# A change to a kernel

A Trainium2 kernel in Tile. Each change is traced through the code before it is run; then its result is given, and at the end why.

## The inputs

From the reference program:

~~~python
D_MODEL = 1024
BATCH = 1
SEQ = 1024
DEPTH = 1
SSM_HEADS = 16
SSM_HEAD_DIM = 64
SSM_WIDTH = SSM_HEADS * SSM_HEAD_DIM
SSM_GROUPS = 2
SSM_STATE = 128
CONV_WIDTH = 4
CHUNK = 128
CONV_DIM = SSM_WIDTH + 2 * SSM_GROUPS * SSM_STATE
ATT_HEADS = 16
ATT_HEAD_DIM = 64
ATT_WIDTH = ATT_HEADS * ATT_HEAD_DIM
Q_BLOCK = 128
MIX_WIDTH = SSM_WIDTH + ATT_WIDTH
D_FF = 4 * D_MODEL
SPLITS = [SSM_WIDTH,
          SSM_WIDTH + CONV_DIM,
          SSM_WIDTH + CONV_DIM + SSM_HEADS,
          SSM_WIDTH + CONV_DIM + SSM_HEADS + ATT_WIDTH,
          SSM_WIDTH + CONV_DIM + SSM_HEADS + 2 * ATT_WIDTH,
          SSM_WIDTH + CONV_DIM + SSM_HEADS + 3 * ATT_WIDTH]
IN_COLS = SPLITS[-1] + ATT_HEADS
DEEPNORM_ALPHA = (2.0 * DEPTH) ** 0.25
DEEPNORM_BETA = (8.0 * DEPTH) ** -0.25
LN_EPS = 1e-5
RMS_EPS = 1e-5
kernel_name = "hymba_ssd_fox_deepnorm_adaln"
_drawn_inputs = setup_inputs
def setup_inputs(seed: int = 0) -> dict:
    key = jax.random.key(seed)
    ks = jax.random.split(key, 24)
    f32 = jnp.float32
    nrm = lambda k, shape, s: jax.random.normal(k, shape, f32) * s
    dt0 = jnp.exp(jax.random.uniform(ks[6], (DEPTH, SSM_HEADS), f32,
                                     np.log(1e-3).astype(np.float32), np.log(1e-1).astype(np.float32)))
    return {
        "x": nrm(ks[0], (BATCH, SEQ, D_MODEL), 1.0),
        "c": nrm(ks[1], (BATCH, D_MODEL), 1.0),
        "w_ada": nrm(ks[2], (DEPTH, D_MODEL, 6 * D_MODEL), 0.5 * D_MODEL ** -0.5),
        "b_ada": nrm(ks[3], (DEPTH, 6 * D_MODEL), 0.01),
        "w_in": nrm(ks[4], (DEPTH, D_MODEL, IN_COLS), D_MODEL ** -0.5),
        "conv_w": nrm(ks[5], (DEPTH, CONV_WIDTH, CONV_DIM), CONV_WIDTH ** -0.5),
        "conv_b": nrm(ks[7], (DEPTH, CONV_DIM), 0.01),
        "dt_bias": dt0 + jnp.log(-jnp.expm1(-dt0)),
        "a_log": jnp.log(jax.random.uniform(ks[8], (DEPTH, SSM_HEADS), f32, 1.0, 16.0)),
        "d_skip": 1.0 + nrm(ks[9], (DEPTH, SSM_HEADS), 0.1),
        "ssm_norm_w": 1.0 + nrm(ks[10], (DEPTH, SSM_WIDTH), 0.05),
        "f_bias": jax.random.uniform(ks[11], (DEPTH, ATT_HEADS), f32, 1.0, 4.0),
        "attn_norm_w": 1.0 + nrm(ks[12], (DEPTH, ATT_WIDTH), 0.05),
        "w_out": nrm(ks[13], (DEPTH, MIX_WIDTH, D_MODEL), DEEPNORM_BETA * MIX_WIDTH ** -0.5),
        "ln1_g": 1.0 + nrm(ks[14], (DEPTH, D_MODEL), 0.05),
        "ln1_b": nrm(ks[15], (DEPTH, D_MODEL), 0.01),
        "w_ff_in": nrm(ks[16], (DEPTH, D_MODEL, D_FF), D_MODEL ** -0.5),
        "w_ff_out": nrm(ks[17], (DEPTH, D_FF, D_MODEL), DEEPNORM_BETA * D_FF ** -0.5),
        "ln2_g": 1.0 + nrm(ks[18], (DEPTH, D_MODEL), 0.05),
        "ln2_b": nrm(ks[19], (DEPTH, D_MODEL), 0.01),
    }
def setup_inputs(seed=0):
    import zlib
    import numpy as np
    out = dict(_drawn_inputs(seed))
    spreads = {}
    factors = {'b_ada': 3.593,
     'conv_b': 8.0,
     'ssm_norm_w': 3.402,
     'attn_norm_w': 3.369,
     'ln1_b': 5.587,
     'ln2_b': 5.694}
    for name, (base, spread) in spreads.items():
        noise = np.random.default_rng([zlib.crc32(name.encode()), seed]).standard_normal(out[name].shape)
        drawn = base * np.exp(spread * noise) if base else spread * noise
        out[name] = __import__('jax').numpy.asarray(drawn.astype(out[name].dtype))
    for name, factor in factors.items():
        out[name] = (out[name] * factor).astype(out[name].dtype)
    return out
~~~

## The kernel

This version passes the check below.

~~~python
from contextlib import ExitStack, contextmanager
import concourse.bass as bass
import concourse.tile as tile
from concourse import mybir
from concourse.masks import make_identity
from concourse._compat import with_exitstack
F32 = mybir.dt.float32
F32R = mybir.dt.float32r
BF16 = mybir.dt.bfloat16
AF = mybir.ActivationFunctionType
ALU = mybir.AluOpType
PSUM = bass.MemoryType.PSUM
DRAM = bass.MemoryType.DRAM
P = 128
D = 1024
T = 1024
KT = D // P
TB = T // P
NH = 16
NPAIR = 8
NF = 32
ALPHA = 2.0 ** 0.25
LN_EPS = 1e-5
RMS_EPS = 1e-5
NEG = -1.0e30
TAPS = None
@with_exitstack
def layer_kernel(ctx, tc, x, xT, c, w_ada, b_ada_t, b_ada, w_in, w_dtf, conv_w, conv_b, dtf_bias,
                 a_log, d_skip, norm_w, w_out, ln1_t, ln_rows, w1, w2, out):
    nc = tc.nc
    def tap(name, t):
        if TAPS is not None and name in TAPS:
            shape = list(t.shape)
            o = nc.dram_tensor(f"tap_{name}", shape, F32, kind="ExternalOutput").ap()
            nc.sync.dma_start(out=o, in_=t)
    cst = ctx.enter_context(tc.tile_pool(name="cst", bufs=1))
    sb = ctx.enter_context(tc.tile_pool(name="sb", bufs=1))
    sm = ctx.enter_context(tc.tile_pool(name="sm", bufs=4))
    ps = ctx.enter_context(tc.tile_pool(name="ps", bufs=1, space=PSUM))
    dr = ctx.enter_context(tc.tile_pool(name="dr", bufs=1, space=DRAM))
    SLOTS = {"hx": 8, "qk": 8, "v": 4, "w": 3, "raw": 2, "P": 5, "pt": 4, "cum": 2, "misc": 3}
    def T4(tag, name, dt=F32, shape=(P, 1024)):
        return sb.tile(list(shape), dt, name=name, tag=tag, bufs=SLOTS[tag])
    def R4(tag, name, shape=(P, 1024)):
        return T4(tag, name, F32R, shape)
    PB = {"mm": 1, "S": 2, "t": 2, "o": 1}
    def PT(tag, name, shape=(P, 512), dt=F32):
        return ps.tile(list(shape), dt, name=name, tag=tag, bufs=PB[tag])
    def mm(o, l, r, start, stop):
        nc.tensor.matmul(o, l, r, start=start, stop=stop)
    def load(o, i):
        return nc.sync.dma_start(out=o, in_=i)
    store = load
    @contextmanager
    def after(ins):
        with tc.issue_after(ins.ins):
            yield
    def split(raw, hi, lo, hi_eng="pool", scale=None, lo_eng="dve"):
        if scale is None:
            if hi_eng == "pool":
                nc.gpsimd.tensor_scalar(hi, raw, 1.0, 1.0, op0=ALU.mult, op1=ALU.mult)
            elif hi_eng == "act":
                nc.scalar.copy(hi, raw)
            else:
                nc.vector.tensor_copy(hi, raw)
            eng = nc.vector if lo_eng == "dve" else nc.gpsimd
            eng.tensor_tensor(lo, raw, hi.bitcast(F32), op=ALU.subtract)
        else:
            nc.scalar.activation(hi, raw, AF.Copy, scale=scale)
            nc.vector.scalar_tensor_tensor(lo, raw, scale, hi.bitcast(F32), op0=ALU.mult, op1=ALU.subtract)
    identf = cst.tile([P, P], F32, name="identf")
    make_identity(nc, identf)
    identb = cst.tile([P, P], BF16, name="identb")
    nc.vector.tensor_copy(identb, identf)
    ones = cst.tile([P, P], F32, name="ones")
    nc.vector.memset(ones, 1.0)
    tri = cst.tile([P, P], F32, name="tri")
    nc.gpsimd.affine_select(tri, ones, pattern=[[1, P]], compare_op=ALU.is_ge, fill=0.0, base=0,
                            channel_multiplier=-1)
    maskf = cst.tile([P, P], F32, name="maskf")
    nc.vector.memset(maskf, 0.0)
    nc.gpsimd.affine_select(maskf, maskf, pattern=[[-1, P]], compare_op=ALU.is_ge, fill=NEG, base=0,
                            channel_multiplier=1)
    maskb = cst.tile([P, P], BF16, name="maskb")
    nc.vector.tensor_copy(maskb, maskf)
    mhalf = cst.tile([P, 8], F32, name="mhalf")
    nc.vector.memset(mhalf, -0.5)
    sgn = cst.tile([P, 32], F32, name="sgn")
    nc.vector.memset(sgn[:, :16], 1.0)
    nc.vector.memset(sgn[:, 16:], -1.0)
    c_sb = cst.tile([P, KT], F32, name="c_sb")
    load(c_sb, c)
    c_act = cst.tile([P, KT], F32, name="c_act")
    nc.scalar.activation(c_act, c_sb, AF.Silu)
    b_t = cst.tile([P, 48], F32, name="b_t")
    load(b_t, b_ada_t)
    SH1, SC1, G1, SH2, SC2, G2 = range(6)
    mod_t = cst.tile([P, 6, KT], F32, name="mod_t")
    def ada_sum(sec, j, tag, name):
        raw = T4(tag, "raw_ada", shape=(P, KT, P))
        load(raw, w_ada[sec * 8 + j])
        nc.gpsimd.tensor_tensor(raw, raw, c_act.unsqueeze(2).broadcast_to([P, KT, P]), op=ALU.mult)
        red = sb.tile([P, P], F32, name="ada_red", tag="q2", bufs=4)
        nc.vector.tensor_reduce(red, raw.rearrange("p k c -> p c k"), axis=mybir.AxisListType.X, op=ALU.add)
        return red
    hT = []
    ADA_TAGS = ["P"] * 5 + ["pt"] * 4 + ["cum"] * 2 + ["P"] * 5
    def h_tile(j):
        pst = PT("t", "ada_ps", (P, 2))
        mm(pst[:, 0:1], ada_sum(SC1, j, ADA_TAGS[2 * j], "r"), ones[:, 0:1], True, True)
        mm(pst[:, 1:2], ada_sum(SH1, j, ADA_TAGS[2 * j + 1], "r"), ones[:, 0:1], True, True)
        nc.vector.scalar_tensor_tensor(mod_t[:, SC1, j:j + 1], pst[:, 0:1], 1.0, b_t[:, 8 + j:9 + j],
                                       op0=ALU.add, op1=ALU.add)
        nc.vector.tensor_tensor(mod_t[:, SH1, j:j + 1], pst[:, 1:2], b_t[:, j:j + 1], op=ALU.add)
        xt = T4("v", "xt")
        load(xt, xT[j * P:(j + 1) * P, :])
        nc.scalar.activation(xt, xt, AF.Identity, scale=mod_t[:, SC1, j:j + 1], bias=mod_t[:, SH1, j:j + 1])
        t = sb.tile([P, 2, T], F32R, name="h_hl", tag="hx", bufs=SLOTS["hx"])
        split(xt, t[:, 0, :], t[:, 1, :], "act")
        hT.append((t[:, 0, :], t[:, 1, :]))
    g_rows = {}
    gsum = {}
    def ada_rest(sec, j):
        red = ada_sum(sec, j, "raw", "r")
        yield
        pst = PT("mm", "adar_ps", (P, P))
        if sec in (G1, G2):
            mm(pst, ones, red, True, True)
            if j == 0:
                gsum[sec] = dr.tile([P, 1024], F32, name=f"grow{sec}")
            g = sb.tile([P, P], F32, name="ada_g", tag="q2", bufs=4)
            nc.vector.tensor_copy(g, pst)
            load(gsum[sec][:, j * P:(j + 1) * P], g)
        else:
            mm(pst[:, 0:1], red, ones[:, 0:1], True, True)
            nc.vector.tensor_tensor(mod_t[:, sec, j:j + 1], pst[:, 0:1], b_t[:, sec * 8 + j:sec * 8 + j + 1], op=ALU.add)
    rest = [(s, j) for s in (SC2, SH2, G2, G1) for j in range(8)]
    pend = []
    def ada_some(n):
        for g in pend:
            next(g, None)
        pend.clear()
        for _ in range(min(n, len(rest))):
            g = ada_rest(*rest.pop(0))
            next(g)
            pend.append(g)
    def w_prep(src, hi_eng="pool", tag="w"):
        raw = T4("raw", "raw_w", shape=(P, KT, P))
        ld = load(raw, src)
        w = []
        for kh in range(2):
            t = R4(tag, "w_hl", (P, 2, 4, P))
            split(raw[:, kh * 4:kh * 4 + 4, :], t[:, 0], t[:, 1], hi_eng)
            w.append(t)
        return w, ld
    def wk_(w, k):
        return w[k // 4][:, 0, k % 4, :], w[k // 4][:, 1, k % 4, :]
    def proj(w, half, M=P, o=None, tag="mm", ks=range(KT)):
        if o is None:
            o = PT(tag, "mm_ps")
        ts = slice(half * 512, half * 512 + 512)
        for k in ks:
            whi, wlo = wk_(w, k)
            mm(o[:M], whi, hT[k][0][:, ts], k == 0, False)
            mm(o[:M], whi, hT[k][1][:, ts], False, False)
            mm(o[:M], wlo, hT[k][0][:, ts], False, k == KT - 1)
        return o
    h_tile(0)
    cw = cst.tile([P, 12, 4], F32, name="cw")
    load(cw, conv_w)
    cb_ = cst.tile([P, 12], F32, name="cb_")
    load(cb_, conv_b)
    dsk = cst.tile([P, 8], F32, name="dsk")
    load(dsk, d_skip)
    nw = cst.tile([P, 16], F32, name="nw")
    load(nw, norm_w)
    l1t = cst.tile([P, 16], F32, name="l1t")
    load(l1t, ln1_t)
    dtfb = cst.tile([P, 32], F32, name="dtfb")
    load(dtfb, dtf_bias.partition_broadcast(P))
    alog = cst.tile([P, 16], F32, name="alog")
    load(alog, a_log.partition_broadcast(P))
    dtf_w = T4("misc", "dtf_w", shape=(P, KT, 32))
    load(dtf_w, w_dtf)
    dtf_t = R4("misc", "dtf_hl", (P, 2, KT, 32))
    split(dtf_w, dtf_t[:, 0], dtf_t[:, 1], "dve")
    ZI, XI, QI, KI, VI = 0, 8, 20, 28, 36
    w_first = [w_prep(w_in[XI + 8], "dve")[0]]
    for j in range(1, KT):
        h_tile(j)
    dtf_raw = T4("misc", "dtf_raw")
    for half in range(2):
        o = proj([dtf_t[:, :, 0:4, :], dtf_t[:, :, 4:8, :]], half, 32, tag=("mm", "o")[half])
        nc.vector.tensor_copy(dtf_raw[:32, half * 512:half * 512 + 512], o[:32])
    tp = PT("t", "t_ps", (P, 8, 32))
    for b in range(TB):
        nc.tensor.transpose(tp[:, b, :], dtf_raw[:32, b * P:(b + 1) * P], identf[:32, :32])
    dtn = cst.tile([P, 8, 32], F32, name="dtn")
    nc.vector.tensor_tensor(dtn, tp, dtfb.unsqueeze(1).broadcast_to([P, 8, 32]), op=ALU.add)
    nc.vector.tensor_tensor(dtn, dtn, sgn.unsqueeze(1).broadcast_to([P, 8, 32]), op=ALU.mult)
    wk = T4("misc", "wk", shape=(P, 4, 256))
    u, s_, s2, q_ = (wk[:, i, :] for i in range(4))
    av = dtn.rearrange("p a b -> p (a b)")
    nc.vector.scalar_tensor_tensor(u, av, -1.0, av, op0=ALU.mult, op1=ALU.min)
    nc.scalar.activation(u, u, AF.Exp)
    nc.vector.tensor_scalar(s_, u, 2.0, None, op0=ALU.add)
    nc.vector.reciprocal(s_, s_)
    nc.vector.tensor_tensor(s_, s_, u, op=ALU.mult)
    nc.vector.tensor_tensor(s2, s_, s_, op=ALU.mult)
    nc.vector.tensor_scalar(q_, s2, 1.0 / 15.0, None, op0=ALU.mult)
    for n in (13, 11, 9, 7, 5, 3):
        nc.vector.scalar_tensor_tensor(q_, q_, 1.0 / n, s2, op0=ALU.add, op1=ALU.mult)
    nc.vector.scalar_tensor_tensor(q_, q_, 1.0, s_, op0=ALU.add, op1=ALU.mult)
    nc.vector.tensor_scalar(u, av, 0.0, None, op0=ALU.max)
    nc.vector.scalar_tensor_tensor(av, q_, 2.0, u, op0=ALU.mult, op1=ALU.add)
    an = cst.tile([P, 16], F32, name="an")
    nc.scalar.activation(an, alog, AF.Exp)
    al = cst.tile([P, 8, 32], F32, name="al")
    nc.vector.tensor_scalar(an, an, -1.0, None, op0=ALU.mult)
    nc.vector.tensor_tensor(al[:, :, :16], dtn[:, :, :16], an.unsqueeze(1).broadcast_to([P, 8, 16]), op=ALU.mult)
    nc.vector.tensor_copy(al[:, :, 16:], dtn[:, :, 16:])
    csp = PT("t", "cs_ps", (P, 8, 32))
    mm(csp.rearrange("p a b -> p (a b)"), tri, al.rearrange("p a b -> p (a b)"), True, True)
    ttp = PT("o", "tt_ps", (P, 8, 32))
    mm(ttp.rearrange("p a b -> p (a b)"), ones, al.rearrange("p a b -> p (a b)"), True, True)
    cs = cst.tile([P, 8, 32], F32, name="cs")
    tot = cst.tile([P, 8, 32], F32, name="tot")
    nc.vector.tensor_copy(tot, ttp)
    nc.vector.tensor_copy(cs, csp)
    off = cst.tile([P, 8, 16], F32, name="off")
    nc.vector.tensor_copy(off[:, 0, :], tot[:, 0, 16:])
    for b in range(1, 7):
        nc.vector.tensor_tensor(off[:, b, :], off[:, b - 1, :], tot[:, b, 16:], op=ALU.add)
    nc.vector.tensor_tensor(cs[:, 1:, 16:], cs[:, 1:, 16:], off[:, 0:7, :], op=ALU.add)
    dte = cst.tile([P, 8, 16], F32, name="dte")
    nc.vector.tensor_tensor(dte, tot[:, :, :16], cs[:, :, :16], op=ALU.subtract)
    nc.scalar.activation(dte, dte, AF.Exp)
    etot = cst.tile([P, 8, 16], F32, name="etot")
    nc.scalar.activation(etot, tot[:, :, :16], AF.Exp)
    rows = T4("misc", "rows")
    for hb in range(2):
        rp = PT("t", "r_ps")
        for b in range(4):
            nc.tensor.transpose(rp[:32, b * P:(b + 1) * P], cs[:, hb * 4 + b, :], identf)
        nc.vector.tensor_copy(rows[:32, hb * 512:hb * 512 + 512], rp[:32])
    rowd = dr.tile([32, T], F32, name="rowd")
    load(rowd, rows[:32])
    def conv_tile(i, utag, atag, w=None, pst=None):
        if w is None:
            w, _ = w_prep(w_in[XI + i])
        u = T4(utag, "conv_u")
        a = T4(atag, "conv_a")
        for half in range(2):
            hs = slice(half * 512, half * 512 + 512)
            o = proj(w, half, o=None if pst is None else pst[:, hs], tag=("mm", "o")[half])
            nc.scalar.copy(u[:, hs], o)
            nc.scalar.activation(a[:, hs], o, AF.Identity, bias=cb_[:, i:i + 1], scale=cw[:, i, 3:4])
        for tapi in (2, 1, 0):
            s = 3 - tapi
            nc.vector.scalar_tensor_tensor(a[:, s:], u[:, :T - s], cw[:, i, tapi:tapi + 1], a[:, s:],
                                           op0=ALU.mult, op1=ALU.add)
        nc.scalar.activation(a, a, AF.Silu)
        return a
    def z_tile(i):
        w, _ = w_prep(w_in[ZI + i])
        z = T4("qk", "z_s")
        for half in range(2):
            o = proj(w, half, tag=("mm", "o")[half])
            nc.scalar.activation(z[:, half * 512:half * 512 + 512], o, AF.Silu)
        return z
    persist = ["P", "P", "P", "P", "P", "pt"]
    CT, BN, CBM = [], [], []
    def group_prep(g):
        wb = w_first[0] if g == 0 else None
        bT = conv_tile(8 + g, "qk", "qk", wb, PT("S", "b_ps", (P, 1024)) if g == 0 else None)
        cT = conv_tile(10 + g, "qk", persist[3 * g], None, PT("S", "c_ps", (P, 1024)) if g == 0 else None)
        bn = T4(persist[3 * g + 1], "b_nat", shape=(P, 8, P))
        cbm = T4(persist[3 * g + 2], "cbm", shape=(P, 8, P))
        btp = PT("S", "s2_ps", (P, 8, P))
        for b in range(8):
            nc.tensor.transpose(btp[:, b, :], bT[:, b * P:(b + 1) * P], identf)
        nc.scalar.copy(bn, btp)
        cbp = PT("S", "s2_ps", (P, 8, P))
        for b in range(8):
            mm(cbp[:, b, :], bT[:, b * P:(b + 1) * P], cT[:, b * P:(b + 1) * P], True, True)
        nc.vector.tensor_tensor(cbm, cbp, tri.unsqueeze(1).broadcast_to([P, 8, P]), op=ALU.mult)
        CT.append(cT)
        BN.append(bn)
        CBM.append(cbm)
    yd = dr.tile([16, P, T], F32, name="yd")
    def ssd(p, xs, z):
        g = p // 4
        h0 = 2 * p
        xp = PT("S", "s2_ps", (P, 8, P))
        for b in range(8):
            nc.tensor.transpose(xp[:, b, :], xs[:, b * P:(b + 1) * P], identf)
        xc = T4("qk", "xc", shape=(P, 8, 2, 64))
        xd = T4("qk", "xd", shape=(P, 8, 2, 64))
        nc.vector.tensor_tensor(xc, xp.rearrange("p c (h d) -> p c h d", h=2),
                                dtn[:, :, h0:h0 + 2].unsqueeze(3).broadcast_to([P, 8, 2, 64]), op=ALU.mult)
        nc.gpsimd.tensor_tensor(xd, xc, dte[:, :, h0:h0 + 2].unsqueeze(3).broadcast_to([P, 8, 2, 64]), op=ALU.mult)
        stp = PT("S", "s2_ps", (P, 8, P))
        for b in range(7):
            mm(stp[:, b, :], BN[g][:, b, :], xd[:, b, :, :].rearrange("p h d -> p (h d)"), True, True)
        pv = T4("pt", "prev", shape=(P, 8, P))
        nc.vector.memset(pv[:, 0, :], 0.0)
        for b in range(7):
            for h in range(2):
                hs = slice(h * 64, h * 64 + 64)
                nc.vector.scalar_tensor_tensor(pv[:, b + 1, hs], pv[:, b, hs], etot[:, b, h0 + h:h0 + h + 1],
                                               stp[:, b, hs], op0=ALU.mult, op1=ALU.add)
        ea = T4("misc", "ea")
        for h in range(2):
            load(ea[h * 64:h * 64 + 64, :], rowd[h0 + h:h0 + h + 1, :].broadcast_to([64, T]))
        nc.scalar.activation(ea, ea, AF.Exp)
        ydg = PT("S", "s2_ps", (P, 8, P))
        for h in range(2):
            ar = T4("cum", "arow", shape=(P, 8, P))
            load(ar.rearrange("p c l -> p (c l)"), rowd[h0 + h:h0 + h + 1, :].broadcast_to([P, T]))
            sc = T4("v", "scores", shape=(P, 8, P))
            nc.gpsimd.tensor_tensor(sc, ar, cs[:, :, h0 + h:h0 + h + 1].broadcast_to([P, 8, P]), op=ALU.subtract)
            nc.vector.tensor_scalar(sc, sc, 0.0, None, op0=ALU.min)
            nc.scalar.activation(sc, sc, AF.Exp)
            nc.vector.tensor_tensor(sc, sc, CBM[g], op=ALU.mult)
            for b in range(8):
                mm(ydg[h * 64:h * 64 + 64, b, :], xc[:, b, h, :], sc[:, b, :], True, True)
        yo = PT("S", "s2_ps", (P, 8, P))
        for b in range(8):
            mm(yo[:, b, :], pv[:, b, :], CT[g][:, b * P:(b + 1) * P], True, True)
        nc.vector.tensor_tensor(ea, yo.rearrange("p c d -> p (c d)"), ea, op=ALU.mult)
        nc.vector.tensor_tensor(ea, ydg.rearrange("p c d -> p (c d)"), ea, op=ALU.add)
        nc.vector.scalar_tensor_tensor(ea, xs, dsk[:, p:p + 1], ea, op0=ALU.mult, op1=ALU.add)
        if p == 0:
            tap("ssdy0", ea)
        nc.vector.tensor_tensor(ea, ea, z, op=ALU.mult)
        store(yd[p], ea)
    group_prep(0)
    xz = [(conv_tile(0, "qk", "qk"), z_tile(0))]
    for p in range(NPAIR):
        wn = w_prep(w_in[XI + p + 1])[0] if p + 1 < NPAIR else None
        ssd(p, *xz[p])
        if p + 1 < NPAIR:
            xz.append((conv_tile(p + 1, "qk", "qk", wn), z_tile(p + 1)))
        if p == 1:
            group_prep(1)
        ada_some(2)
    marks = {}
    def qkv(p, st):
        ws = [w_prep(w_in[QI + p])]
        for n, idx, scale in (("q", KI + p, 0.125), ("k", VI + p, 1.0), ("v", None, None)):
            w, _ = ws[-1]
            if idx is not None:
                ws.append(w_prep(w_in[idx]))
                marks["w"] = ws[-1][1]
                st[n] = ts = [R4("qk", f"{n}_st") for _ in range(2)]
            else:
                vT = T4("misc", "vT")
                st["v"] = []
            for half in range(2):
                hs = slice(half * 512, half * 512 + 512)
                o = PT("mm" if p or half else "o", "mm_ps")
                proj(w, half, o=o, ks=range(0, 4))
                yield
                proj(w, half, o=o, ks=range(4, 8))
                if idx is not None:
                    e = sm.tile([P, 512], F32, name="qk_e", tag="o_half", bufs=2)
                    nc.scalar.activation(e, o, AF.Copy, scale=scale)
                    for h in range(2):
                        mine = slice(h * 64, h * 64 + 64)
                        other = slice(64 - h * 64, 128 - h * 64)
                        t = ts[h]
                        nc.gpsimd.tensor_scalar(t[mine, hs], e[mine, :], 1.0, 1.0, op0=ALU.mult, op1=ALU.mult)
                        nc.vector.tensor_tensor(t[other, hs], e[mine, :], t[mine, hs].bitcast(F32), op=ALU.subtract)
                else:
                    nc.scalar.copy(vT[:, hs], o)
                yield
        for half in range(2):
            vt = R4("v", "v_s", (P, 4, 2, P))
            o = PT("t", "t_ps", (P, 4, 2, 64))
            for b in range(4):
                nc.tensor.transpose(o[:, b, :, :].rearrange("p h d -> p (h d)"),
                                    vT[:, (half * 4 + b) * P:(half * 4 + b + 1) * P], identf)
            nc.scalar.copy(vt[:, :, :, 0:64], o)
            nc.vector.tensor_tensor(vt[:, :, :, 64:128], o, vt[:, :, :, 0:64].bitcast(F32), op=ALU.subtract)
            st["v"].append(vt)
            yield
    def probs(st, h, g, cum):
        q1, k = st["q"][h], st["k"][h]
        q2 = st["q2"].pop((h, g))
        out = []
        for i in range(2):
            tb = 2 * g + i
            W = (tb + 1) * P
            if g >= 2:
                sp = PT("S", "s_ps", (P, 1024))
                pt = T4("P", "probs")[:, :W]
            elif i == 0:
                sp2 = PT("S", "s_ps", (P, 1024))
                pt2 = T4("P", "probs")
                sp, pt = sp2, pt2[:, :W]
            else:
                sp, pt = sp2[:, 512:], pt2[:, W - P:2 * W - P]
            for s0 in range(0, W, 512):
                s1 = min(W, s0 + 512)
                last = s1 == W
                mm(sp[:, s0:s1], q1[:, tb * P:(tb + 1) * P], k[:, s0:s1], True, False)
                mm(sp[:, s0:s1], q2[:, i * P:(i + 1) * P], k[:, s0:s1], False, not last)
                if last:
                    mm(sp[:, tb * P:W], identb, maskb, False, True)
            m = sm.tile([P, 4], F32, name="m", tag="m", bufs=6)
            nc.vector.tensor_tensor_reduce(out=pt, in0=sp[:, :W], in1=cum[:, :W], op0=ALU.add,
                                           op1=ALU.max, scale=1.0, scalar=-3.0e38, accum_out=m[:, 0:1])
            nc.vector.tensor_scalar(m[:, 1:2], m[:, 0:1], -1.0, None, op0=ALU.mult)
            nc.scalar.activation(pt, pt, AF.Exp, bias=m[:, 1:2], scale=1.0, accum_out=m[:, 2:3])
            nc.vector.reciprocal(m[:, 3:4], m[:, 2:3])
            nc.gpsimd.tensor_scalar(pt, pt, m[:, 3:4], 1.0, op0=ALU.mult, op1=ALU.mult)
            out.append(pt)
        return out
    def swap(st, h, g):
        q1 = st["q"][h]
        t0 = 2 * g * P
        q2 = sb.tile([P, 256], F32R, name="q2", tag="q2", bufs=4)
        store(q2[0:64, :].bitcast(F32), q1[64:128, t0:t0 + 256].bitcast(F32))
        store(q2[64:128, :].bitcast(F32), q1[0:64, t0:t0 + 256].bitcast(F32))
        st.setdefault("q2", {})[h, g] = q2
    def weigh(st, h, g, pts, og):
        for cc in range(g + 1):
            last = cc == g
            n = 384 if last else 512
            tp = PT("t", "t_ps")
            blocks = [(0, 0, 0), (0, 1, 128)] + ([(1, 1, 256)] if last else [(1, 0, 256), (1, 1, 384)])
            for sbi, ti, at in blocks:
                s = 2 * cc + sbi
                nc.tensor.transpose(tp[:, at:at + P], pts[ti][:, s * P:(s + 1) * P], identf)
            hl = R4("pt", "pt_hl", (P, 2, 512))
            nc.scalar.copy(hl[:, 0, :n], tp[:, :n])
            nc.vector.tensor_tensor(hl[:, 1, :n], tp[:, :n], hl[:, 0, :n].bitcast(F32), op=ALU.subtract)
            for sbi in range(2):
                s = 2 * cc + sbi
                lv = st["v"][s // 4][:, s % 4, h, :]
                for e in range(2):
                    if last and sbi == 1:
                        mm(og[:, 128:256], lv, hl[:, e, 256:384], False, e == 1)
                    else:
                        mm(og, lv, hl[:, e, sbi * 256:sbi * 256 + 256], cc == 0 and sbi == 0 and e == 0, False)
    def finish(p, g, o, yT):
        gs = slice(g * 256, g * 256 + 256)
        for h in range(2):
            mine = slice(h * 64, h * 64 + 64)
            other = slice(64 - h * 64, 128 - h * 64)
            ot = sm.tile([P, 256], F32, name="o_half", tag="o_2", bufs=2)
            nc.scalar.copy(ot[mine, :], o[other, h, :])
            nc.vector.tensor_tensor(yT[mine, gs], o[mine, h, :], ot[mine, :], op=ALU.add)
        if g == 3:
            if p == 0:
                tap("yatt0", yT)
            ld = store(yd[8 + p], yT)
            if p == NPAIR - 1:
                marks["last"] = ld
    def mod_row(sec, tag, name):
        g = T4(tag, name)
        bb = T4("v", "b_row")
        load(g, gsum[sec])
        load(bb, b_ada[sec * 1024:(sec + 1) * 1024].unsqueeze(0).broadcast_to([P, 1024]))
        nc.vector.scalar_tensor_tensor(g, g, 1.0, bb, op0=ALU.add, op1=ALU.add)
        return g
    def row(i, tag, name):
        r = T4(tag, name) if tag != "hx" else sb.tile([P, 1024], F32, name=name, tag="hx", bufs=SLOTS["hx"])
        load(r, ln_rows[i:i + 1, :].broadcast_to([P, 1024]))
        return r
    def wout_prep(k, tag):
        raw = T4("raw", "raw_o")
        load(raw, w_out[k * P:(k + 1) * P, :])
        if tag == "hx":
            t = sb.tile([P, 2, 1024], F32R, name="wo_hl", tag="hx", bufs=SLOTS["hx"])
            hi, lo = t[:, 0, :], t[:, 1, :]
        else:
            hi = R4(tag, "wo_hi")
            lo = R4(tag, "wo_lo")
        if k % 2:
            nc.gpsimd.tensor_scalar(raw, raw, nw[:, k:k + 1], 1.0, op0=ALU.mult, op1=ALU.mult)
            split(raw, hi, lo, "act", lo_eng="pool")
        else:
            split(raw, hi, lo, scale=nw[:, k:k + 1])
        return hi, lo
    def y_block(part, tb, rtag):
        raw = T4(rtag, "y_raw", shape=(P, KT, P))
        with after(marks["last"] if "last" in marks else marks["w"]):
            marks["y", part, tb] = load(raw, yd[part * 8:part * 8 + 8, :, tb * P:(tb + 1) * P].rearrange("k p t -> p k t"))
        parts = []
        for kh in range(2):
            t = R4("w" if "last" not in marks else "P", "y_hl", (P, 2, 4, P))
            split(raw[:, kh * 4:kh * 4 + 4, :], t[:, 0], t[:, 1], "act", lo_eng="pool" if part else "dve")
            parts.append(t)
        nc.scalar.activation(raw, raw, AF.Square)
        red = sb.tile([P, P], F32, name="sq_red", tag="q2", bufs=4)
        nc.vector.tensor_reduce(red, raw.rearrange("p k t -> p t k"), axis=mybir.AxisListType.X, op=ALU.add)
        return [parts, red]
    def y_rms(y):
        o = PT("S" if "last" in marks else "t", "rms_ps", (P, 2))
        mm(o[:, 0:1], y[1], ones[:, 0:1], True, True)
        r = sm.tile([P, 2], F32, name="r_rms", tag="r_rms", bufs=4)
        nc.vector.tensor_scalar(r[:, 0:1], o[:, 0:1], 1.0 / 1024.0, RMS_EPS, op0=ALU.mult, op1=ALU.add)
        nc.gpsimd.tensor_tensor(r[:, 1:2], r[:, 0:1], mhalf[:, 0:1], op=ALU.pow)
        y[1] = r[:, 1:2]
    def out_mm(o, y, wo, half, ks):
        ds = slice(half * 512, half * 512 + 512)
        for k in ks:
            yhi, ylo = y[0][k // 4][:, 0, k % 4, :], y[0][k // 4][:, 1, k % 4, :]
            mm(o, yhi, wo[k][0][:, ds], k == 0, False)
            mm(o, yhi, wo[k][1][:, ds], False, False)
            mm(o, ylo, wo[k][0][:, ds], False, k == KT - 1)
    u0d = dr.tile([TB, P, D], F32, name="u0d")
    def out_ssm(part1):
        with after(marks["w"]):
            wo = [wout_prep(k, "hx") for k in range(KT)]
        y = y_block(0, 0, "raw")
        y_rms(y)
        g1row = mod_row(G1, "v", "g1row")
        part1["g1row"] = g1row
        for tb in range(TB):
            u = T4("misc", "u0")
            nxt = None
            for half in range(2):
                ds = slice(half * 512, half * 512 + 512)
                if half == 0:
                    late = "last" in marks
                o = PT(("mm", "o", "t", "t")[(2 * tb + half) % 4] if late else "mm", "mm_ps")
                out_mm(o, y, wo, half, range(0, 4))
                yield
                if half == 0:
                    load(u, x[tb * P:(tb + 1) * P, :])
                    nxt = y_block(0, tb + 1, "raw") if tb + 1 < TB else None
                out_mm(o, y, wo, half, range(4, 8))
                if half == 1 and nxt is not None:
                    y_rms(nxt)
                e = sm.tile([P, 512], F32, name="o_e", tag="o_half", bufs=2)
                nc.vector.scalar_tensor_tensor(e, o, y[1], g1row[:, ds], op0=ALU.mult, op1=ALU.mult)
                nc.vector.scalar_tensor_tensor(u[:, ds], u[:, ds], ALPHA, e, op0=ALU.mult, op1=ALU.add)
                yield
            store(u0d[tb], u)
            y = nxt
            if tb == 3:
                tags = ["qk"] * 4 + ["pt"] * 2 + ["v", "w"]
                with after(marks["y", 0, 4]):
                    part1["wo"] = [wout_prep(8 + k, tags[k]) for k in range(KT)]
    PIECES = {p: (1, 1, 2, 3) for p in range(NPAIR)}
    PIECES[6] = (2, 2, 2, 1)
    PIECES[7] = (0, 1, 3, 4)
    part1 = {}
    sts = [dict() for _ in range(NPAIR)]
    for _ in qkv(0, sts[0]):
        pass
    units = [(p, g, h) for p in range(NPAIR) for g in range(4) for h in range(2)]
    cums = {}
    ys = {}
    def start(unit):
        p, g, h = unit
        if g == 0 and h == 0:
            for hh in range(2):
                cum = T4("cum", "cumrow")
                marks["cum"] = load(cum, rowd[16 + 2 * p + hh:17 + 2 * p + hh, :].broadcast_to([P, T]))
                cums[hh] = cum
            ys[p] = T4("misc", "y_attT")
        return probs(sts[p], h, g, cums[h])
    swap(sts[0], 0, 0)
    swap(sts[0], 1, 0)
    pts = start(units[0])
    fill = None
    ops = None
    for n, (p, g, h) in enumerate(units):
        if g == 0 and h == 0:
            fill = qkv(p + 1, sts[p + 1]) if p + 1 < NPAIR else out_ssm(part1)
        if g == 3 and h == 1 and p + 1 < NPAIR:
            for _ in fill:
                pass
        if n + 2 < len(units):
            p2, g2, h2_ = units[n + 2]
            swap(sts[p2], h2_, g2)
        nxt = start(units[n + 1]) if n + 1 < len(units) else None
        for _ in range(PIECES[p][g]):
            next(fill, None)
        if h == 0:
            ops = PT("o", "o_ps", (P, 2, 256))
        weigh(sts[p], h, g, pts, ops[:, h, :])
        if h == 1:
            finish(p, g, ops, ys[p])
            if g in (1, 3) or p == 7:
                ada_some(2 if p == 6 else 1)
        pts = nxt
    g2t = cst.tile([P, 8], F32, name="g2t")
    b2t = cst.tile([P, 8], F32, name="b2t")
    nc.vector.scalar_tensor_tensor(g2t, mod_t[:, SC2, :], 1.0, l1t[:, 0:8], op0=ALU.add, op1=ALU.mult)
    nc.vector.scalar_tensor_tensor(b2t, mod_t[:, SC2, :], 1.0, l1t[:, 8:16], op0=ALU.add, op1=ALU.mult)
    nc.vector.tensor_tensor(b2t, b2t, mod_t[:, SH2, :], op=ALU.add)
    def norm(u, o=None, act=False):
        st = sm.tile([P, 2, 6], F32, name="bn", tag="bn", bufs=2)
        mv = sm.tile([P, 4], F32, name="mv", tag="mv", bufs=2)
        for i in range(2):
            ds = slice(i * 512, i * 512 + 512)
            if o is not None:
                nc.vector.tensor_tensor(u[:, ds], u[:, ds], o[:, ds], op=ALU.add)
            nc.vector.bn_stats(st[:, i, :], u[:, ds])
        nc.vector.bn_aggr(mv[:, 0:2], st)
        nc.vector.tensor_scalar(mv[:, 2:3], mv[:, 1:2], LN_EPS, None, op0=ALU.add)
        nc.gpsimd.tensor_tensor(mv[:, 3:4], mv[:, 2:3], mhalf[:, 0:1], op=ALU.pow)
        if act:
            nc.vector.scalar_tensor_tensor(mv[:, 2:3], mv[:, 0:1], -1.0, mv[:, 3:4], op0=ALU.mult, op1=ALU.mult)
            nc.scalar.activation(u, u, AF.Identity, bias=mv[:, 2:3], scale=mv[:, 3:4])
        else:
            nc.vector.tensor_scalar(u, u, mv[:, 0:1], mv[:, 3:4], op0=ALU.subtract, op1=ALU.mult)
    for _ in fill:
        pass
    wo = part1["wo"]
    g1row = part1["g1row"]
    x2d = dr.tile([TB, P, D], F32, name="x2d")
    h2 = [[[sb.tile([P, 4, 512], F32R, name="h2_hl", tag="hx", bufs=SLOTS["hx"]) for _ in range(2)]
           for _ in range(2)] for _ in range(2)]
    def to_h2(tb, u):
        ts = slice(tb % 4 * P, (tb % 4 + 1) * P)
        for hb in range(2):
            tp = PT("S", "t_ps")
            ht = sm.tile([P, 4, P], F32, name="h2_t", tag="o_half", bufs=2)
            for b in range(4):
                k = hb * 4 + b
                nc.tensor.transpose(tp[:, b * P:(b + 1) * P], u[:, k * P:(k + 1) * P], identf)
            for b in range(4):
                k = hb * 4 + b
                nc.scalar.activation(ht[:, b, :], tp[:, b * P:(b + 1) * P], AF.Identity, bias=b2t[:, k:k + 1],
                                     scale=g2t[:, k:k + 1])
            hi, lo = h2[tb // 4][hb]
            split(ht, hi[:, :, ts], lo[:, :, ts], "act")
        store(x2d[tb], u)
    y = y_block(1, 0, "cum")
    y_rms(y)
    before = None
    for tb in range(TB):
        ynext = y_block(1, tb + 1, "cum") if tb + 1 < TB else None
        u = T4("misc", "u1")
        load(u, u0d[tb])
        for half in range(2):
            ds = slice(half * 512, half * 512 + 512)
            o = PT(("mm", "o", "t", "t")[(2 * tb + half) % 4], "mm_ps")
            out_mm(o, y, wo, half, range(KT))
            if half == 1 and ynext is not None:
                y_rms(ynext)
            e = sm.tile([P, 512], F32, name="o_e", tag="o_half", bufs=2)
            nc.vector.scalar_tensor_tensor(e, o, y[1], g1row[:, ds], op0=ALU.mult, op1=ALU.mult)
            nc.vector.tensor_tensor(u[:, ds], u[:, ds], e, op=ALU.add)
        norm(u)
        if before is not None:
            to_h2(*before)
        before = (tb, u)
        y = ynext
    to_h2(*before)
    acctags = ["pt"] * 4 + ["P"] * 3 + ["cum"]
    acc = [None] * TB
    with after(marks["y", 1, 7]):
        g2row = mod_row(G2, "cum", "g2row")
    def ff1(f):
        with after(marks["y", 1, 7]):
            w, _ = w_prep(w1[f], tag=("w", "P")[f % 2])
        ahi = R4("qk", "a_hi")
        alo = R4("qk", "a_lo")
        for half in range(2):
            hs = slice(half * 512, half * 512 + 512)
            o = PT(("mm", "t", "o", "t")[(2 * f + half) % 4], "mm_ps")
            for k in range(KT):
                xhi, xlo = (t[:, k % 4, :] for t in h2[half][k // 4])
                whi, wlo = wk_(w, k)
                mm(o, whi, xhi, k == 0, False)
                mm(o, whi, xlo, False, False)
                mm(o, wlo, xhi, False, k == KT - 1)
            r = sm.tile([P, 512], F32, name="ffr", tag="o_half", bufs=2)
            nc.scalar.activation(r, o, AF.Relu)
            nc.gpsimd.tensor_tensor(r, r, r, op=ALU.mult)
            nc.scalar.copy(ahi[:, hs], r)
            nc.vector.tensor_tensor(alo[:, hs], r, ahi[:, hs].bitcast(F32), op=ALU.subtract)
        return ahi, alo
    def w2_prep(f, tag):
        raw = T4("raw", "raw_w2")
        with after(marks["y", 1, 7]):
            load(raw, w2[f * P:(f + 1) * P, :])
        nc.gpsimd.tensor_tensor(raw, raw, g2row, op=ALU.mult)
        hi = R4(tag, "w2_hi")
        lo = R4(tag, "w2_lo")
        split(raw, hi, lo, "act")
        return hi, lo
    groups = [2] * 14 + [4]
    f = 0
    for gi, gf in enumerate(groups):
        final = gi == len(groups) - 1
        a = []
        w = []
        for i in range(gf):
            a.append(ff1(f))
            w.append(w2_prep(f, "v" if i < 2 else "misc" if i == 2 else "w"))
            f += 1
        if final:
            with after(marks["y", 1, 7]):
                ln2g = row(2, "hx", "ln2g")
                ln2b = row(3, "hx", "ln2b")
        for tb in range(TB):
            ts = slice(tb * P, (tb + 1) * P)
            o = PT("S", "s_ps", (P, 1024))
            for half in range(2):
                ds = slice(half * 512, half * 512 + 512)
                for i in range(gf):
                    mm(o[:, ds], a[i][0][:, ts], w[i][0][:, ds], i == 0, False)
                    mm(o[:, ds], a[i][0][:, ts], w[i][1][:, ds], False, False)
                    mm(o[:, ds], a[i][1][:, ts], w[i][0][:, ds], False, i == gf - 1)
            u = acc[tb]
            if gi == 1 and tb == 0:
                with after(marks["y", 1, 7]):
                    ln1g = row(0, "misc", "ln1g")
                    ln1b = row(1, "misc", "ln1b")
                nc.gpsimd.tensor_scalar(ln1g, ln1g, ALPHA, 1.0, op0=ALU.mult, op1=ALU.mult)
                nc.gpsimd.tensor_scalar(ln1b, ln1b, ALPHA, 1.0, op0=ALU.mult, op1=ALU.mult)
            if gi == tb + 1:
                x2 = T4("misc", "x2")
                load(x2, x2d[tb])
                nc.gpsimd.tensor_tensor(x2, x2, ln1g, op=ALU.mult)
                nc.gpsimd.tensor_tensor(x2, x2, ln1b, op=ALU.add)
                nc.gpsimd.tensor_tensor(u, u, x2, op=ALU.add)
            if gi == 0:
                u = acc[tb] = T4(acctags[tb], "ffacc")
                nc.scalar.copy(u, o)
            elif not final:
                nc.vector.tensor_tensor(u, u, o, op=ALU.add)
            else:
                norm(u, o, act=True)
                for hf, eng in enumerate((nc.gpsimd, nc.vector)):
                    ds = slice(hf * 512, hf * 512 + 512)
                    eng.tensor_tensor(u[:, ds], u[:, ds], ln2g[:, ds], op=ALU.mult)
                    eng.tensor_tensor(u[:, ds], u[:, ds], ln2b[:, ds], op=ALU.add)
                    store(out[ts, ds], u[:, ds])
_OUTS = [((1024, 1024), "float32")]
def prepare(inputs):
    import numpy as np
    n = {k: np.asarray(v) for k, v in inputs.items()}
    cc = np.ascontiguousarray
    def cols(w, first, count):
        return w[:, first:first + count * 128].reshape(8, 128, count, 128).transpose(2, 1, 0, 3)
    x = n["x"][0]
    w_in = n["w_in"][0]
    zc, xb, dtc, qc = 0, 1024, 2560, 2576
    fc = qc + 3 * 1024
    order = np.concatenate([cols(w_in, zc, 8), cols(w_in, xb, 12), cols(w_in, qc, 24)], axis=0)
    w_dtf = np.concatenate([w_in[:, dtc:dtc + 16], w_in[:, fc:fc + 16]], axis=1)
    t8 = lambda v: v.reshape(-1, 128).T
    return {
        "x": cc(x),
        "xT": cc(x.T),
        "c": cc(t8(n["c"][0])),
        "w_ada": cc(cols(n["w_ada"][0], 0, 48)),
        "b_ada_t": cc(t8(n["b_ada"][0])),
        "b_ada": cc(n["b_ada"][0]),
        "w_in": cc(order),
        "w_dtf": cc(w_dtf.reshape(8, 128, 32).transpose(1, 0, 2)),
        "conv_w": cc(n["conv_w"][0].reshape(4, 12, 128).transpose(2, 1, 0)),
        "conv_b": cc(t8(n["conv_b"][0])),
        "dtf_bias": cc(np.concatenate([n["dt_bias"][0], n["f_bias"][0]])),
        "a_log": cc(n["a_log"][0]),
        "d_skip": cc(t8(np.repeat(n["d_skip"][0], 64))),
        "norm_w": cc(t8(np.concatenate([n["ssm_norm_w"][0], n["attn_norm_w"][0]]))),
        "w_out": cc(n["w_out"][0]),
        "ln1_t": cc(t8(np.concatenate([n["ln1_g"][0], n["ln1_b"][0]]))),
        "ln_rows": cc(np.stack([n["ln1_g"][0], n["ln1_b"][0], n["ln2_g"][0], n["ln2_b"][0]])),
        "w1": cc(cols(n["w_ff_in"][0], 0, 32)),
        "w2": cc(n["w_ff_out"][0]),
    }
def kernel(**inputs):
    import concourse.bacc as bacc
    from concourse.bass_utils import run_bass_kernel_spmd
    nc = bacc.Bacc("TRN2", target_bir_lowering=False, num_devices=1)
    laid = prepare(inputs)
    arrays, args = {}, []
    for name, a in laid.items():
        arrays[f"in_{name}_dram"] = a
        args.append(nc.dram_tensor(f"in_{name}_dram", a.shape, mybir.dt.from_np(a.dtype), kind="ExternalInput").ap())
    for i, (shape, dtype) in enumerate(_OUTS):
        args.append(nc.dram_tensor(f"out_{i}_dram", shape, F32, kind="ExternalOutput").ap())
    with tile.TileContext(nc, schedule_with_timeline_sim=True) as tc:
        layer_kernel(tc, *args)
    r = run_bass_kernel_spmd(nc, [arrays], core_ids=[0])
    return r.results[0]["out_0_dram"].reshape(1, 1024, 1024)
~~~

## The check

Each version is built for the chip and then run in the instruction-level simulator with its race detector on. The run must end, and the outputs must be finite and agree with the reference within bounds. A version can fail by a data race, a semaphore race, a deadlock, NaN or inf, wrong values, a read of memory that it has not written, or a refusal by the build. The simulator fills memory that was never written with NaN and refuses most reads of bytes that still belong to an earlier tile. Tile gives a tile its slot at its first write; tiles of one tag take their slots in the order in which the code first writes them, while other ready work may be reordered; a deadlock over slots is found when the kernel is built.

## Change 1, to the kernel above

~~~diff
--- before.py
+++ after.py
@@ -489,7 +489,7 @@
             marks["y", part, tb] = load(raw, yd[part * 8:part * 8 + 8, :, tb * P:(tb + 1) * P].rearrange("k p t -> p k t"))
         parts = []
         for kh in range(2):
-            t = R4("w" if "last" not in marks else "P", "y_hl", (P, 2, 4, P))
+            t = R4("w" if "last" not in marks or (part, tb, kh) == (1, 0, 1) else "P", "y_hl", (P, 2, 4, P))
             split(raw[:, kh * 4:kh * 4 + 4, :], t[:, 0], t[:, 1], "act", lo_eng="pool" if part else "dve")
             parts.append(t)
         nc.scalar.activation(raw, raw, AF.Square)
@@ -512,9 +512,10 @@
             mm(o, ylo, wo[k][0][:, ds], False, k == KT - 1)
     u0d = dr.tile([TB, P, D], F32, name="u0d")
     def out_ssm(part1):
+        y = y_block(0, 0, "raw")
         with after(marks["w"]):
             wo = [wout_prep(k, "hx") for k in range(KT)]
-        y = y_block(0, 0, "raw")
+        yield
         y_rms(y)
         g1row = mod_row(G1, "v", "g1row")
         part1["g1row"] = g1row
@@ -525,7 +526,7 @@
                 ds = slice(half * 512, half * 512 + 512)
                 if half == 0:
                     late = "last" in marks
-                o = PT(("mm", "o", "t", "t")[(2 * tb + half) % 4] if late else "mm", "mm_ps")
+                o = PT(("t", "t", "mm", "o")[(2 * tb + half) % 4] if late else "mm", "mm_ps")
                 out_mm(o, y, wo, half, range(0, 4))
                 yield
                 if half == 0:
@@ -540,13 +541,18 @@
                 yield
             store(u0d[tb], u)
             y = nxt
-            if tb == 3:
-                tags = ["qk"] * 4 + ["pt"] * 2 + ["v", "w"]
-                with after(marks["y", 0, 4]):
-                    part1["wo"] = [wout_prep(8 + k, tags[k]) for k in range(KT)]
+            tags = ["qk"] * 4 + ["pt"] * 2 + ["v", "w"]
+            if tb == 1:
+                with after(marks["y", 0, 2]):
+                    part1["wo"] = [wout_prep(8 + k, tags[k]) for k in range(2)]
+            if "last" in marks and len(part1["wo"]) == 2:
+                with after(marks["y", 0, tb + 1]):
+                    part1["wo"] += [wout_prep(8 + k, tags[k]) for k in range(2, KT)]
+            if tb == 5:
+                part1["y"] = y_block(1, 0, "cum")
     PIECES = {p: (1, 1, 2, 3) for p in range(NPAIR)}
     PIECES[6] = (2, 2, 2, 1)
-    PIECES[7] = (0, 1, 3, 4)
+    PIECES[7] = (1, 1, 2, 3)
     part1 = {}
     sts = [dict() for _ in range(NPAIR)]
     for _ in qkv(0, sts[0]):
@@ -570,10 +576,13 @@
     ops = None
     for n, (p, g, h) in enumerate(units):
         if g == 0 and h == 0:
-            fill = qkv(p + 1, sts[p + 1]) if p + 1 < NPAIR else out_ssm(part1)
+            fill = qkv(p + 1, sts[p + 1]) if p + 1 < NPAIR else fill
         if g == 3 and h == 1 and p + 1 < NPAIR:
             for _ in fill:
                 pass
+            if p == NPAIR - 2:
+                fill = out_ssm(part1)
+                next(fill)
         if n + 2 < len(units):
             p2, g2, h2_ = units[n + 2]
             swap(sts[p2], h2_, g2)
@@ -631,7 +640,7 @@
             hi, lo = h2[tb // 4][hb]
             split(ht, hi[:, :, ts], lo[:, :, ts], "act")
         store(x2d[tb], u)
-    y = y_block(1, 0, "cum")
+    y = part1["y"]
     y_rms(y)
     before = None
     for tb in range(TB):
~~~

### Trace

1. The diff, hunk by hunk.
 - `y_block`: the second half-tile of block (1, 0) moves from tag "P" to tag "w".
 - `out_ssm` head: `y_block(0, 0, "raw")` now comes before the eight "hx" `wout_prep` calls. A bare `yield` is placed before `y_rms` and `mod_row(G1, ...)`.
 - PSUM tags of the late `o` tiles: ("mm","o","t","t") becomes ("t","t","mm","o").
 - The part-1 `wout_prep` calls: k = 0, 1 after tb 1, and k = 2..7 at the first block end where "last" is marked. `y_block(1, 0, "cum")` moves to the end of tb 5.
 - `PIECES[7]`: (0,1,3,4) becomes (1,1,2,3).
 - Unit loop: `out_ssm` is created and stepped once in unit (6,3,1). At p = 7 `fill` is kept.
 - `y = part1["y"]` replaces the late call.

2. Tag "w", 3 slots. By the time "last" is set, where is the generator? Unit (6,3,1) uses the first `yield`. Units of p = 7 give 2·(1+1+2+3) = 14 further steps. Each tb has 4 yields, so 14 steps end at the second yield of tb 3. `y_block(0, 4)` has therefore been issued with "w" (two tiles). "last" is set in `finish` of (7,3,1), after its pieces. At the end of tb 3 the list has length 2 and "last" is present, so k = 2..7 are prepared, with k = 7 in "w": hi takes the third slot and lo waits for block (0, 4) to be consumed in tb 4. The remaining slot then goes to the second half-tile of (1, 0). Three slots suffice.

3. Tag "P", 5 slots, around the moved `y_block(1, 0)`. At the end of tb 5 block (0, 6) holds two slots, (1, 0) takes one, and (0, 7) in tb 6 takes two: five in all. Blocks (0, 6) and (0, 7) are consumed by the drain before (1, 1) needs two. If both halves of (1, 0) were in "P", (0, 7) would have to wait for block (0, 6). The "w" placement avoids that. Closed.

4. Tag "qk", 8 slots. The k = 0, 1 preparations after tb 1 need four tiles while attention p = 7 still uses four (`q_st`, `k_st`, two each). The four of p = 6 are last read by `probs` of (6,3,1), issued before. 4 + 4 = 8. Tiles for k = 2, 3 wait for p = 7's four, whose readers are all written by then. Tags "pt" (four tiles) and "v" (two) come after "last", as attention ends.

5. Tag "hx": the eight `wo_hl` tiles replace `hT`. The loop `for _ in fill: pass` runs `qkv(7)` to its end just before `next(fill)`, so every projection reading `hT` is written first. `marks["w"]` exists from `qkv`. `y_block(0, 0)` reads `yd[0:8]`, stored by `ssd`. `part1["wo"]` is looked up only when "last" is in `marks`, after tb 1 created it. `marks["y", 0, 2]` is set within tb 1, and `marks["y", 0, tb + 1]` for tb 3 is (0, 4), set. Closed.

6. `mod_row(G1, "v", "g1row")` now runs on the first resumption after the bare `yield`. Who writes `gsum[G1]`, and is that complete at this point? The writer is `ada_rest`: its first step runs `red = ada_sum(sec, j, "raw", "r")` and stops at `yield`. Only its second step runs `load(gsum[sec][:, j * P:(j + 1) * P], g)`. That second step is made by the next call of `ada_some`, through `for g in pend: next(g, None)`.

7. Count of `rest`: 32 items in the order SC2, SH2, G2, G1, eight each. The SSD loop calls `ada_some(2)` eight times: 16 popped. Attention p = 0..5 calls `ada_some(1)` at g = 1 and g = 3 with h = 1: 12 more, 28 popped. At p = 6 the argument is 2: the call in (6,1,1) pops items 29 and 30 (G1, j = 4, 5), and the call in (6,3,1) stores those and pops items 31 and 32 (G1, j = 6, 7). These last two have then only done their `ada_sum`. Their stores to columns 768..1023 of `gsum[G1]` wait for the next `ada_some` call.

8. The next call is in unit (7,0,1): `if g in (1, 3) or p == 7: ada_some(...)` stands under `if h == 1`. It also comes after `weigh` and `finish` of that unit.

9. The reader: in unit (7,0,0) `for _ in range(PIECES[p][g]): next(fill, None)` now makes one step, since `PIECES[7][0]` is 1. `fill` is the generator stopped at its bare `yield`, so this step runs `y_rms(y)` and `mod_row`, with `load(g, gsum[sec])` over all 1024 columns. That is one unit earlier than the call that stores j = 6 and 7. Under the old `PIECES[7][0]` of 0 the first step of `out_ssm` fell in (7,1,0), after the flush in (7,0,1). The added first step in (6,3,1) does not reach `mod_row`, so it is the new piece at g = 0 that moves the read ahead of the writes.

10. Can the scheduler or a dependency repair the order? Dependencies are taken from the order in which the code writes the accesses. The load of `gsum[G1]` is written first, so the later stores of columns 768..1023 become writes after a read, held behind it. The load waits for columns 0..767 only. `gsum[G1]` is a DRAM tile from a pool with one buffer and its own name; no earlier line fills columns 768..1023. The tile itself exists, because j = 0 was flushed long before, so no name error stops the build. The access is ordered, hence not a data race, but those bytes have no writer before the read.

11. What follows from it: the load takes 256 never-written columns, which hold the simulator's NaN fill, into `g1row`; `scalar_tensor_tensor(g, g, 1.0, bb, ...)` would keep it, and `e` of half 1 would carry it into `u0d` and the output. The read comes before any such arithmetic.

12. The remaining place, the PSUM tags of late tiles: each is allocated through `PT`, within "t" 2, "mm" 1 and "o" 1, and released after `e`. The `late` flag is taken at half 0, so tb 3 half 1 keeps "mm". Tag "q2", 4 slots, holds the `sq_red` of (1, 0) until its `y_rms` after the drain, beside one or two others. Neither closes a cycle.

13. Weighing: the slot changes hold by count. The read of `gsum[G1]` columns 768..1023 ahead of their writers is fixed by program order, so it is met on every schedule. The forecast is a failure by reading memory that was never written, with NaN in the output as its later symptom.

Verdict before the run: it reads memory that it has not written, or goes out of bounds (chance of passing: 4 in 100).

### Result

The version produced NaN or inf.

~~~text
NonfiniteError: grow2_6390 has 65536 nan elements, 50%
~~~

## Trying a fix

`grow2` is `gsum[G1]`: 65536 of its 128 x 1024 elements, 50%, are NaN, so 512 columns lack a writer. Step 9 finds the early read but puts it in (7,0,0), where 256 would be missing. After the new `next(fill)` in (6,3,1), `PIECES[6][3]` is 1 and steps `out_ssm` again, into `mod_row`. By then (6,1,1) has flushed j = 3; j = 4, 5 are pending and j = 6, 7 still in `rest`. All eight stores must precede (6,3,1). Two items per call from p = 4 give 16 + 8 + 8 = 32 popped by (5,3,1), the last flushed in (6,1,1). Moving the read would give back the early start; `G2` is stored earlier still.

~~~diff
--- before.py
+++ after.py
@@ -596,5 +596,5 @@
             finish(p, g, ops, ys[p])
             if g in (1, 3) or p == 7:
-                ada_some(2 if p == 6 else 1)
+                ada_some(2 if p >= 4 else 1)
         pts = nxt
     g2t = cst.tile([P, 8], F32, name="g2t")
~~~

All columns of `gsum[G1]` are then stored before `mod_row` is written. Two pending `ada_red` tiles beside two `q2` tiles fill the four slots, as p = 6 already did; each flush falls on a completed projection, so "mm" is free to turn over. The "v" tiles of `mod_row` wait for the weighing of (6,3,1), which needs nothing from them. The remaining risk is a slot cycle that the patch brings in, or a race that the NaN hid in the late tiles. Chance of passing: 82 in 100.

The patched version passed the check.

The pass confirms that the eight G1 stores now come before the read, and that slots and order hold in this build; it was not run on a chip. The patch cures the fault and keeps the whole change, giving up only the G1 sums beside p = 6. "must precede (6,3,1)" is too strict: before its piece step suffices. "would give back the early start" is too: only `mod_row` and the first `e` need wait.

## Why change 1 failed

A read of a DRAM tile depends only on writes that the code has written before it; a later store is held behind the read and cannot mend `g1row`. Before the change `out_ssm` first ran in (7,1,0), after (7,0,1) had flushed the last items. A chip would be harmed: the load takes whatever those DRAM bytes held. Not run on a chip.

The trace in hindsight. The trace reached the right read, `mod_row` loading an incomplete `gsum[G1]`, but placed it in the wrong unit; the checker reported it as NaN in the tensor read. Steps 6 and 7 hold.

Step 9 is false: "it is the new piece at g = 0 that moves the read ahead of the writes". The old piece `PIECES[6][3]` already makes the step, before that unit's `ada_some`.
Step 10, "columns 0..767 only": 0..511.
Step 11, "256 never-written columns": 512.
Step 13, "columns 768..1023": 512..1023.
Step 2, "14 steps end at the second yield of tb 3": one tb step precedes them, so 15 end at the third.

The patched version's pass shows no build deadlock from the slot moves in steps 2 to 4.

To carry over. When a generator's start is moved into an earlier unit, count every `next` made in that same unit, the existing `PIECES` loop included, and compare with how many delayed `ada_some` stores have been written by then.
